# A change to a kernel

A Trainium2 kernel in raw Bass. Each change is traced through the code before it is run; then its result is given, and at the end why.

## The inputs

From the reference program:

~~~python
D_MODEL = 1024
BATCH = 1
SEQ = 512
DEPTH = 1
HEAD_DIM = 64
N_MOBA_HEADS = 6
N_FOX_HEADS = 6
CONV_CH = 256
MOBA_W = N_MOBA_HEADS * HEAD_DIM
FOX_W = N_FOX_HEADS * HEAD_DIM
MIX_W = MOBA_W + FOX_W + CONV_CH
SPLIT_SIZES = [MOBA_W, MOBA_W, MOBA_W, FOX_W, FOX_W, FOX_W, N_FOX_HEADS, CONV_CH, CONV_CH, CONV_CH]
IN_W = int(sum(SPLIT_SIZES))
SPLIT_IDX = [int(v) for v in np.cumsum(SPLIT_SIZES)[:-1]]
MOBA_BLOCK = 256
MOBA_TOPK = 3
MOBA_Q_CHUNK = 32
FOX_Q_BLOCK = 128
CONV_WIDTH = 3
REL_BUCKETS = 32
REL_MAX_DIST = 128
D_FF = -(-8 * D_MODEL // (3 * 256)) * 256
RMS_EPS = 1e-6
kernel_name = "hybrid_moba_fox_shortconv_block"
_drawn_inputs = setup_inputs
def setup_inputs(seed: int = 0) -> dict:
    key = jax.random.key(seed)
    ks = jax.random.split(key, 14)
    f32 = jnp.float32
    nrm = lambda k, shape, s: (jax.random.normal(k, shape, f32) * s).astype(f32)
    return {
        "x": nrm(ks[0], (BATCH, SEQ, D_MODEL), 1.0),
        "w_in": nrm(ks[1], (DEPTH, D_MODEL, IN_W), D_MODEL ** -0.5),
        "b_f": 2.0 + nrm(ks[2], (DEPTH, N_FOX_HEADS), 0.1),
        "conv_w": nrm(ks[3], (DEPTH, CONV_WIDTH, CONV_CH), CONV_WIDTH ** -0.5),
        "w_out": nrm(ks[4], (DEPTH, MIX_W, D_MODEL), MIX_W ** -0.5),
        "rel_bias": nrm(ks[5], (REL_BUCKETS, N_MOBA_HEADS), 0.5),
        "g_pre_mix": 1.0 + nrm(ks[6], (DEPTH, D_MODEL), 0.05),
        "g_post_mix": 1.0 + nrm(ks[7], (DEPTH, D_MODEL), 0.05),
        "g_pre_ffn": 1.0 + nrm(ks[8], (DEPTH, D_MODEL), 0.05),
        "g_post_ffn": 1.0 + nrm(ks[9], (DEPTH, D_MODEL), 0.05),
        "w_gate": nrm(ks[10], (DEPTH, D_MODEL, D_FF), D_MODEL ** -0.5),
        "w_up": nrm(ks[11], (DEPTH, D_MODEL, D_FF), D_MODEL ** -0.5),
        "w_down": nrm(ks[12], (DEPTH, D_FF, D_MODEL), D_FF ** -0.5),
    }
def setup_inputs(seed=0):
    import zlib
    import numpy as np
    out = dict(_drawn_inputs(seed))
    spreads = {}
    factors = {'b_f': 18.787}
    for name, (base, spread) in spreads.items():
        noise = np.random.default_rng([zlib.crc32(name.encode()), seed]).standard_normal(out[name].shape)
        drawn = base * np.exp(spread * noise) if base else spread * noise
        out[name] = __import__('jax').numpy.asarray(drawn.astype(out[name].dtype))
    for name, factor in factors.items():
        out[name] = (out[name] * factor).astype(out[name].dtype)
    return out
~~~

## The kernel

This version passes the check below. Parts that the changes do not touch are left out, as marked.

~~~python
from contextlib import ExitStack
import concourse.bass as bass
from concourse import mybir
ALU = mybir.AluOpType
ACT = mybir.ActivationFunctionType
F32 = mybir.dt.float32
F32R = mybir.dt.float32r
BF16 = mybir.dt.bfloat16
P = 128
SEQ = 512
D = 1024
TT = SEQ // P
KT = D // P
# ... lines 14 to 24 left out
SCALE = DH ** -0.5
# ... lines 26 to 87 left out
    return G != F_GROUP and G < CONV_GROUP and (G if G < 3 else G - 4) % 3 != 2
def finished(g):
    if g < 0:
        return []
    p, s = divmod(g, 8)
    if p < PAIRS - 1:
        return [group(p + 1, j) for j in range(3) if (8 * j + 7) // 3 == s]
    if p == PAIRS - 1:
        return [CONV_GROUP + m for m in range(6) if (8 * m + 7) // 6 == s]
    return []
def splits_at(g):
    if g < 0:
        return []
    p, s = divmod(g, 8)
    if p < PAIRS - 1:
        return [u for at, u in ((0, 3 * p + 5), (1, 3 * p + 6), (5, 3 * p + 7)) if at == s]
    return [3 * PAIRS + 2 + g - 8 * (PAIRS - 1)]
def hybrid_block(nc, x, w_in_units, w_f, b_f, conv_w, w_out, rel_bias, bucket_onehot, g_pre_mix, g_post_mix,
                 g_pre_ffn, g_post_ffn, w_gate_units, w_up_units, w_down, out):
    rel_rows = nc.dram_tensor("rel_rows", (N_MOBA, REL), F32, kind="Internal")
    cum_rows = nc.dram_tensor("cum_rows", (N_FOX, SEQ), F32, kind="Internal")
    x1_rows = nc.dram_tensor("x1_rows", (SEQ, D), F32, kind="Internal")
    with ExitStack() as ctx:
        def sem(name):
            return ctx.enter_context(nc.semaphore(name))
        base = (nc.sbuf_base + 63) // 64 * 64
        KB = 1024
        def at(name, offset, shape, dt=F32):
            return nc.alloc_sbuf_tensor_at(name, shape, dt, offset=base + offset)
        o = 0
        x_sb = at("x_sb", o, [P, TT, D])
        h2_f = [at(f"h2_f{t}", o + 4 * KB * t, [P, KT, P]) for t in range(TT)]; o += 16 * KB
        hn = at("hn", o, [P, 2 * KT * SEQ], F32R)
        hn_hi, hn_lo = (hn[:, KT * SEQ * n:KT * SEQ * (n + 1)].rearrange("p (k n) -> p k n", k=KT) for n in range(2))
        h2_hl = hn[:, :].rearrange("p (k h two n) -> p k h two n", k=KT, h=2, two=2)
        sp_s1, sp_v6, sp_v67, sp_g2, sp_c11 = (at(name, o + (4 * (n // 2) + 2 + n % 2) * KB, [P, HALF])
                                               for n, name in enumerate(("sp_s1", "sp_v6", "sp_v67", "sp_g2",
                                                                         "sp_c11")))
        o += 32 * KB
        cat_hi = at("cat_hi", o, [P, KT, SEQ], F32R)
        cat_lo = at("cat_lo", o + 16 * KB, [P, KT, SEQ], F32R)
        tok_hi = at("tok_hi", o, [P, 4, HK, HALF], F32R)
        tok_f = at("tok_f", o + 16 * KB, [P, 4, HK, HALF])
        tok_lo = at("tok_lo", o + 16 * KB, [P, 4, HK, HALF], F32R)
        o += 32 * KB
        raw = [at(f"raw{n}", o + 4 * KB * n, [P, KT, P]) for n in range(RAW)]; o += 4 * KB * RAW
        w_hi = [at(f"w_hi{n}", o + 8 * KB * n, [P, KT, P], F32R) for n in range(4)]
        w_lo = [at(f"w_lo{n}", o + 8 * KB * n + 4 * KB, [P, KT, P], F32R) for n in range(4)]; o += 32 * KB
        a = o
        v_hl = [at("v_hl0", a, [P, TT, 2, P], F32R), at("v_hl1", a + 56 * KB, [P, TT, 2, P], F32R)]
        o_sum = at("o_sum", a + 60 * KB, [P, SEQ])
        vT = at("vT", a + 6 * KB, [P, SEQ])
        logits = at("logits", a + 8 * KB, [P, 2, SEQ])
        probs = [at("probs0", a + 12 * KB, [P, SEQ]), at("probs1", a + 14 * KB, [P, SEQ])]
        pT_hi = at("pT_hi", a + 16 * KB, [P, TT, SEQ], F32R)
# ... lines 143 to 148 stand in the diff
            q_lh[s] = at(f"q_lh{s}", a + (36 + 12 * s) * KB, [P, 2, SEQ], F32R)
            k_hl[s] = at(f"k_hl{s}", a + (40 + 12 * s) * KB, [P, 2, SEQ], F32R)
        conv_c = at("conv_c", a + 32 * KB, [P, SEQ])
        conv_y = at("conv_y", a + 34 * KB, [P, SEQ])
        conv_o = at("conv_o", a + 36 * KB, [P, SEQ])
        conv_u = at("conv_u", a + 38 * KB, [P, 2 + SEQ])
        bias = at("bias", a + 62 * KB, [P, 2, 2, SEQ])
        ext_at = [a, a + 8 * KB, a + 48 * KB, a + 40 * KB]
        ext_hi = [at(f"ext_hi{n}", ext_at[n], [P, KT, P], F32R) for n in range(4)]
        ext_lo = [at(f"ext_lo{n}", ext_at[n] + 4 * KB, [P, KT, P], F32R) for n in range(4)]
        fst_hi = [at(f"fst_hi{n}", a + (32 - 8 * n) * KB, [P, KT, P], F32R) for n in range(2)]
        fst_lo = [at(f"fst_lo{n}", a + (36 - 8 * n) * KB, [P, KT, P], F32R) for n in range(2)]
        mix_y = at("mix_y", a + 16 * KB, [P, 2, D])
        g_post_mix_b = at("g_post_mix_b", a + 56 * KB, [P, D])
        g_pre_ffn_b = at("g_pre_ffn_b", a + 60 * KB, [P, D])
        mix_sq = at("mix_sq", a + 64 * KB, [P, D])
        act = at("act", a, [P, FT, SEQ])
        silu_g = at("silu_g", a + 59 * KB, [P, 2, SEQ])
        form_hi = [at("form_hi0", 96 * KB, [P, 7, HK, P], F32R), at("form_hi1", 0, [P, 7, HK, P], F32R)]
        form_lo = [at("form_lo0", a + 44 * KB, [P, 7, HK, P], F32R), at("form_lo1", 112 * KB, [P, 7, HK, P], F32R)]
        sum_f = at("sum_f", a + 63 * KB, [P, 4, HK, P])
        down_x = at("down_x", 74 * KB, [P, DK, SEQ])
        down_y = at("down_y", 48 * KB, [P, DK, SEQ])
        down_s = at("down_s", 0, [P, DK, HALF])
        da_hi = [at("da_hi0", 96 * KB, [P, DK, HALF], F32R), at("da_hi1", 16 * KB, [P, DK, HALF], F32R)]
        da_lo = [at("da_lo0", a + 44 * KB, [P, DK, HALF], F32R), at("da_lo1", 27 * KB, [P, DK, HALF], F32R)]
        dw_hi = [at(f"dw_hi{n}", where, [P, 2, SEQ], F32R)
                 for n, where in enumerate((107 * KB, a + 67 * KB, 112 * KB, 120 * KB))]
        dw_lo = [at(f"dw_lo{n}", where, [P, 2, SEQ], F32R)
                 for n, where in enumerate((a + 63 * KB, a + 55 * KB, 116 * KB, 124 * KB))]
        c21 = at("c21", 11 * KB, [P, 2, SEQ])
        c11 = at("c11", 38 * KB, [P, 2, SEQ])
        c12 = at("c12", 42 * KB, [P, 2, SEQ])
        c22 = at("c22", 70 * KB, [P, 2, SEQ])
        x1_sb = at("x1_sb", 48 * KB, [P, TT, D])
        g_post_ffn_b = at("g_post_ffn_b", a + 59 * KB, [P, D])
        ff_sq = at("ff_sq", a + 71 * KB, [P, SEQ])
        o = a + 71 * KB
        up_sb = at("up_sb", o, [P, 2, SEQ])
        probs.append(at("probs2", o, [P, SEQ])); o += 2 * KB
        o_top = at("o_top", o, [DH, SEQ]); o += 2 * KB
        ident = at("ident", o, [P, P]); o += 512
        g_mix_c = at("g_mix_c", o, [P, KT]); o += 32
        conv_w_c = at("conv_w_c", o, [P, 2, 3]); o += 32
        wf_raw = at("wf_raw", o, [P, KT, N_FOX]); o += 192
        wf_hl = at("wf_hl", o, [P, KT, LO_COL + N_FOX], F32R); o += 1216
        eps = at("eps", o, [P, 1]); o += 32
        bf_c = at("bf_c", o, [N_FOX, 1]); o += 32
        relb = at("relb", o, [BUCKETS + 1, N_MOBA]); o += 32
        sumsq = at("sumsq", o, [P, 4, TT]); o += 64
        half_sum = at("half_sum", o, [P, TT, 2]); o += 32
        half_eps = at("half_eps", o, [P, TT]); o += 32
        std = at("std", o, [P, 4, TT]); o += 64
        rstd = at("rstd", o, [P, 4, TT]); o += 64
        neg_max = at("neg_max", o, [P, STEPS]); o += 192
        row_sum = at("row_sum", o, [P, STEPS]); o += 192
        row_inv = at("row_inv", o, [P, STEPS]); o += 192
        assert base + o <= nc.sbuf_usable_end, (base + o, nc.sbuf_usable_end)
        onehot = at("onehot", a + 62 * KB, [BUCKETS + 1, REL])
        rel_row = at("rel_row", a + 65 * KB, [N_MOBA, REL])
        f_one = at("f_one", 56 * KB, [N_FOX, SEQ])
        f_log = at("f_log", 58 * KB, [N_FOX, SEQ])
        f_abs = at("f_abs", 70 * KB, [N_FOX, SEQ])
        f_z = at("f_z", 72 * KB, [N_FOX, SEQ])
        f_cum = at("f_cum", 74 * KB, [N_FOX, SEQ])
        bank = ctx.enter_context(nc.psum_tensor("bank", [P, 8, SEQ], F32))
        x_in = [sem(f"x_in{t}") for t in range(TT)]
        tables_in = sem("tables_in")
        small_in = sem("small_in")
        wf_in = sem("wf_in")
        raw_in = [sem(f"raw_in{n}") for n in range(RAW)]
        bias_in = [sem(f"bias_in{n}") for n in range(2)]
        rel_out = sem("rel_out")
        cum_out = sem("cum_out")
        g_post_mix_in = sem("g_post_mix_in")
        g_pre_ffn_in = sem("g_pre_ffn_in")
        g_ffn_in = sem("g_ffn_in")
        out_done = sem("out_done")
        consts_done = sem("consts_done")
        after_set = sem("after_set")
# ... lines 229 to 234 stand in the diff
        xT_done = sem("xT_done")
        hn_hi_done = sem("hn_hi_done")
        hn_lo_done = sem("hn_lo_done")
        hi_done = sem("hi_done")
        lo_done = sem("lo_done")
        wf_hi_done = sem("wf_hi_done")
        wf_lo_done = sem("wf_lo_done")
        proj_done = sem("proj_done")
        proj_hi = sem("proj_hi")
        proj_read = sem("proj_read")
        swapped = [sem(f"swapped{n}") for n in range(2)]
        vT_done = sem("vT_done")
        v_hi_done = sem("v_hi_done")
        v_lo_done = sem("v_lo_done")
        f_z_part = sem("f_z_part")
        f_z_done = sem("f_z_done")
        f_log_done = sem("f_log_done")
        f_cum_done = sem("f_cum_done")
        s_done = sem("s_done")
        biased = sem("biased")
        masked = sem("masked")
        exp_done = sem("exp_done")
        inv_done = sem("inv_done")
        normed = sem("normed")
        t_done = sem("t_done")
        pT_hi_done = sem("pT_hi_done")
        pT_lo_done = sem("pT_lo_done")
        pv_done = sem("pv_done")
        o_top_done = sem("o_top_done")
        o_summed = sem("o_summed")
        o_hi = sem("o_hi")
        o_lo = sem("o_lo")
        conv_step = sem("conv_step")
        conv_hi = sem("conv_hi")
        conv_lo = sem("conv_lo")
        mix_unit_used = sem("mix_unit_used")
        mix_done = sem("mix_done")
        mix_normed = sem("mix_normed")
        x1_done = sem("x1_done")
        h2_done = sem("h2_done")
        h2T_done = sem("h2T_done")
        h2_hi = sem("h2_hi")
        h2_lo = sem("h2_lo")
        gate_done = sem("gate_done")
        up_done = sem("up_done")
        silu_done = sem("silu_done")
        act_done = sem("act_done")
        down_in = {"x": [sem(f"down_x_in{g}") for g in range(DG)], "y": [sem(f"down_y_in{g}") for g in range(DG)]}
        down_added = {"x": [sem(f"down_x_added{g}") for g in range(DG)],
                      "y": [sem(f"down_y_added{g}") for g in range(DG)]}
        down_sum = sem("down_sum")
        da_hi_done = sem("da_hi_done")
        da_lo_done = sem("da_lo_done")
        dw_hi_done = sem("dw_hi_done")
        dw_lo_done = sem("dw_lo_done")
        dw_used = sem("dw_used")
        down_tile = sem("down_tile")
        kept = sem("kept")
        joined = sem("joined")
        u3_done = sem("u3_done")
        c_scaled = sem("c_scaled")
        half_sq_done = sem("half_sq_done")
        half_eps_done = sem("half_eps_done")
        half_scaled = sem("half_scaled")
        y_done = sem("y_done")
        x1_out = [sem(f"x1_out{t}") for t in range(TT)]
        x1_back = sem("x1_back")
        h2_f_done = sem("h2_f_done")
        tok_sum = sem("tok_sum")
        tok_hi_done = sem("tok_hi_done")
        tok_lo_done = sem("tok_lo_done")
        form_sum = sem("form_sum")
        form_rest_sum = sem("form_rest_sum")
        form_hi_done = sem("form_hi_done")
        form_lo_done = sem("form_lo_done")
        prod = sem("prod")
        s1_done = sem("s1_done")
        p1_done = sem("p1_done")
        c11_kept = sem("c11_kept")
        c11_done = sem("c11_done")
        post = sem("post")
# ... lines 316 to 321 stand in the diff
                          SEQ * n_half:SEQ * (n_half + 1)].rearrange("(k p) n -> p k n", p=P)
        def down_raw(s):
            n, g = divmod(s, DG)
            which, by, count = DOWN_SOURCE[n]
            k0, k1 = DOWN_GROUPS[g]
            return ((down_x, down_y)[which == "y"][:, k0:k1, :], (down_in if by == "in" else down_added)[which][g],
                    16 * count)
        def down_form(n):
            first, second = slice(0, HALF), slice(HALF, SEQ)
            if n == 0:
                return act[:, 0:DK, first]
            if n == 1:
                return act[:, DK:FT, first]
            if n == 6:
                return act[:, DK:FT, second]
            return down_s[:, :, :]
        def raw_count(q):
            return 16 * ((U_GU + 2 * PLAIN + 2 * q) // RAW + 1)
        def h2_part(t, b, part):
            return h2_hl[:, 4 * b:4 * b + 4, t // 2, part, P * (t % 2):P * (t % 2 + 1)]
        def halves_of(u):
            return raw[u][:, :, :].rearrange("p (h k) n -> p h k n", h=2)
        def split_slot(u):
            if U_WOUT <= u < U_GU:
                slot = WOUT_SLOT[u - U_WOUT]
                if isinstance(slot, int):
                    return w_hi[slot], w_lo[slot]
                return ext_hi[int(slot[3])], ext_lo[int(slot[3])]
            if U_GU <= u < U_GU + 2:
                return fst_hi[u - U_GU], fst_lo[u - U_GU]
            return w_hi[u % 4], w_lo[u % 4]
        block = ctx.enter_context(nc.Block())
        @block.sync
        def _(sp):
            def load(u, src, free_value=None):
                if free_value is not None:
                    sp.wait_ge(lo_done, free_value)
                sp.dma_start(raw[u % RAW][:, :, :], src).then_inc(raw_in[u % RAW], 16)
            def unit(w, n):
                return w[n].rearrange("p (k n) -> p k n", n=P)
            def rows(w, k):
                return w[P * k:P * (k + 1), :].rearrange("p (k n) -> p k n", n=P)
            for t in range(TT):
                sp.dma_start(x_sb[:, t, :], x[P * t:P * (t + 1), :]).then_inc(x_in[t], 16)
            load(0, unit(w_in_units, 0))
            sp.dma_start(g_mix_c[:, :], g_pre_mix).then_inc(small_in, 16)
            sp.dma_start(bf_c[:, :], b_f).then_inc(small_in, 16)
            sp.dma_start(conv_w_c[:, :, :], conv_w).then_inc(small_in, 16)
            load(1, unit(w_in_units, 1))
            load(2, unit(w_in_units, 2))
            sp.dma_start(wf_raw[:, :, :], w_f).then_inc(wf_in, 16)
            for u in range(3, U_WOUT):
                load(u, unit(w_in_units, u), u - RAW + 1 if u >= RAW else None)
            for n, k in enumerate(WOUT_ORDER):
                load(U_WOUT + n, rows(w_out, k), U_WOUT + n - RAW + 1)
# ... lines 377 to 413 left out
        def _(pool):
            nc.gpsimd.memset(eps[:, :], EPS).then_inc(consts_done, 1)
# ... lines 416 to 429 left out
            def load_bias(p):
# ... lines 431 to 437 left out
                for h in range(2):
# ... lines 439 to 442 left out
                    pool.dma_start(bias[:, s, h, :], src).then_inc(bias_in[s], 16)
            def mask(p, h, i):
# ... lines 445 to 449 left out
                block_of = bias[:, s, h, P * i:P * (i + 1)]
# ... lines 451 to 460 left out
                    pool.wait_ge(f_cum_done, 1)
                    pool.dma_start(cum_rows.ap(), f_cum[:, :]).then_inc(cum_out, 16)
            for p in range(MOBA_PAIRS, PAIRS):
                for h in range(2):
                    mask(p, h, 3)
                if p + 1 < PAIRS:
                    load_bias(p + 1)
                for i in (2, 1, 0):
                    mask(p, 0, i)
                if p + 1 < PAIRS:
                    swap(p + 1)
                for i in (2, 1, 0):
                    mask(p, 1, i)
            pool.wait_ge(pv_done, 2 * PAIRS)
            pool.wait_ge(biased, STEPS)
            pool.dma_start(g_post_mix_b[:, :], g_post_mix.partition_broadcast(P)).then_inc(g_post_mix_in, 16)
            pool.wait_ge(o_lo, PAIRS)
            pool.dma_start(g_pre_ffn_b[:, :], g_pre_ffn.partition_broadcast(P)).then_inc(g_pre_ffn_in, 16)
            for t in range(TT):
                pool.wait_ge(x1_done, t + 1)
                pool.dma_start(x1_rows.ap()[P * t:P * (t + 1), :], x_sb[:, t, :]).then_inc(x1_out[t], 16)
            def weight_sums(par, read):
                gate, up = raw[2 * par], raw[2 * par + 1]
                pool.wait_ge(raw_in[2 * par], read)
                pool.wait_ge(raw_in[2 * par + 1], read)
                a11 = gate[:, 0:HK, :]
                a21, a22 = up[:, 0:HK, :], up[:, HK:KT, :]
                nc.gpsimd.tensor_tensor(sum_f[:, 0, :, :], a21, a22, ALU.add).then_inc(form_sum, 1)
                nc.gpsimd.tensor_tensor(sum_f[:, 2, :, :], a11, a21, ALU.subtract).then_inc(form_sum, 1)
            with pool.Fori(1, SP_PAIRS // 2) as i:
                for par in range(2):
                    pool.wait_ge(form_lo_done, i * 8 + (4 * par - 4 + H3B + 1))
                    weight_sums(par, i * 16 + raw_count(par))
            pool.wait_ge(act_done, FT)
            pool.dma_start(g_post_ffn_b[:, :], g_post_ffn.partition_broadcast(P)).then_inc(g_ffn_in, 16)
            def add_down(which, f_half, n_half, n, g):
                k0, k1 = DOWN_GROUPS[g]
                dst = (down_x, down_y)[which == "y"]
                pool.wait_ge(dw_lo_done, DG * n + g + 1)
                pool.dma_start(dst[:, k0:k1, :], down_block(f_half, n_half, g), accum_op=ALU.add
                               ).then_inc(down_added[which][g], 16)
            for g in range(DG):
                pool.wait_ge(down_in["y"][g], 16)
                add_down("x", 0, 1, 0, g)
            for g in range(DG):
                add_down("x", 1, 1, 2, g)
            for g in range(DG):
                add_down("x", 1, 0, 3, g)
            for g in range(DG):
                add_down("y", 0, 1, 4, g)
        @block.scalar
        def _(act_e):
            def split(u, value=None):
                hi, _ = split_slot(u)
                v = u if value is None else value
                act_e.wait_ge(raw_in[u % RAW], 16 * (v // RAW + 1) if value is None else value)
# ... lines 517 to 530 stand in the diff
                act_e.wait_ge(xT_done, k + 1)
                nc.scalar.activation(hn_hi[:, k, :], bank[:, XT_BANKS[k], :], ACT.Copy,
                                     scale=g_mix_c[:, k:k + 1]).then_inc(hn_hi_done, 1)
                if k == KT // 2 - 1:
                    split(1)
            split(2)
            act_e.wait_ge(wf_in, 16)
            act_e.wait_ge(consts_done, 4)
            nc.scalar.copy(wf_hl[:, :, 0:N_FOX], wf_raw[:, :, :]).then_inc(wf_hi_done, 1)
            split(3)
            def evac_hi(G):
                if G == F_GROUP or G >= CONV_GROUP:
                    return
                p, j = (0, G) if G < 3 else ((G - 4) // 3 + 1, (G - 4) % 3)
                if j == 2:
                    return
                act_e.wait_ge(proj_done, G + 1)
                if p >= 2 and j == 0:
                    act_e.wait_ge(s_done, 8 * (p - 1))
                dst = (q_hl, k_hl)[j][p % 2]
                for h in range(2):
                    last = nc.scalar.activation(dst[0:DH, h, :], bank[DH * h:DH * (h + 1), PROJ[G % 2], :], ACT.Copy,
                                                scale=SCALE if j == 0 else 1.0)
                last.then_inc(proj_hi, 1)
            def evac_v(p):
                act_e.wait_ge(vT_done, p + 1)
                if p >= 2:
                    act_e.wait_ge(pv_done, 2 * (p - 1))
                nc.scalar.copy(v_hl[p % 2][:, :, :, 0:DH],
                               bank[:, VTBANK, :].rearrange("p (j h d) -> p j h d", j=TT, h=2)).then_inc(v_hi_done, 1)
            def evac_pT(g):
                i = query_tile(g)
                act_e.wait_ge(t_done, g + 1)
                if g >= 4:
                    act_e.wait_ge(pv_done, g // 4)
                nc.scalar.copy(pT_hi[:, 0:i + 1, P * i:P * (i + 1)],
                               bank[:, TBANK[g % 2], 0:P * (i + 1)].rearrange("p (j q) -> p j q", q=P)
                               ).then_inc(pT_hi_done, 1)
            def evac_o_top(head):
                act_e.wait_ge(pv_done, head + 1)
                if head >= 1:
                    act_e.wait_ge(o_summed, head)
                nc.scalar.copy(o_top[:, :], bank[DH:P, OBANK, :]).then_inc(o_top_done, 1)
            def evac_o(p):
                act_e.wait_ge(o_summed, 2 * p + 2)
                nc.scalar.copy(cat_hi[:, p, :], o_sum[:, :]).then_inc(o_hi, 1)
            def forget_log():
                act_e.wait_ge(f_z_done, 2)
                nc.scalar.activation(f_abs[:, :], f_abs[:, :], ACT.Exp, scale=-1.0).then_inc(f_log_done, 1)
                act_e.wait_ge(f_log_done, 1)
                nc.scalar.activation(f_log[:, :], f_abs[:, :], ACT.Ln, bias=1.0).then_inc(f_log_done, 1)
            evac_hi(group(0, 0))
            split(4)
            evac_hi(group(0, 1))
            nc.scalar.preload_act_table_set("natural_log_exp_and_others")
            conv_hi_at = {5: 0, 8: 1}
            for g in range(STEPS + 2):
                p, s = divmod(g, 8)
                if g < STEPS:
# ... lines 590 to 593 left out
                    nc.scalar.activation(probs[g % 3][:, 0:n], logits[:, g % 2, 0:n], ACT.Exp, scale=-1.0,
                                         bias=neg_max[:, g:g + 1], accum_out=row_sum[:, g:g + 1]
# ... lines 596 to 630 left out
            nc.scalar.preload_act_table(ACT.Sqrt)
# ... lines 632 to 639 left out
            for t in range(TT):
# ... lines 641 to 648 left out
                sum_squares(SQ2, t, bank[:, b:b + 2, :].rearrange("p a n -> p (a n)"), mix_sq[:, :])
                act_e.wait_ge(x1_done, t + 1)
                sum_squares(SQ3, t, x_sb[:, t, :], mix_sq[:, :])
# ... lines 652 to 744 left out
                    turn(i * 2 + par, par)
            for q in (LAST_Q - 1, LAST_Q):
                turn(q, q % 2)
            silu_second(LAST_Q, LAST_Q % 2)
            act_e.wait_ge(prod, 7 * SP_PAIRS)
            keep_at = {DG + 4: (0, c11), 3 * DG + 4: (2, c22), 4 * DG + 4: (3, c12)}
            for s in range(2, 4 * DG):
                down_hi(s)
                if s % DG == 3:
                    down_form_hi(s // DG + 1)
                if s in keep_at:
                    keep(*keep_at[s])
            def half_square(n, t, h, src):
                nc.scalar.activation(ff_sq[:, :], src, ACT.Square, accum_out=half_sum[:, t, h:h + 1]
                                     ).then_inc(half_sq_done, 1)
                act_e.wait_ge(half_sq_done, n + 1)
            def first_half(n, t, h, src):
                half_square(n, t, h, src)
                nc.scalar.activation(half_eps[:, t:t + 1], half_sum[:, t, h:h + 1], ACT.Identity, bias=eps[:, :],
                                     scale=1.0 / D).then_inc(half_eps_done, 1)
            def second_half(n, t, h, src):
                half_square(n, t, h, src)
                act_e.wait_ge(half_eps_done, t + 1)
                nc.scalar.activation(std[:, SQ4, t:t + 1], half_sum[:, t, h:h + 1], ACT.Sqrt,
                                     bias=half_eps[:, t:t + 1], scale=1.0 / D).then_inc(std_done, 1)
            act_e.wait_ge(joined, 1)
            for t in range(2):
                first_half(t, t, 0, c11[:, t, :])
            for s in range(4 * DG, 6 * DG + 2):
                down_hi(s)
                if s % DG == 3:
                    down_form_hi(s // DG + 1)
                if s in keep_at:
                    keep(*keep_at[s])
            act_e.wait_ge(joined, 2)
            for t in range(2):
                second_half(2 + t, t, 1, c12[:, t, :])
            for s in range(6 * DG + 2, DOWN_SPLITS):
                down_hi(s)
            for t in range(2):
                act_e.wait_ge(joined, 3 + t)
                first_half(4 + t, 2 + t, 1, c22[:, t, :])
            for t in range(2):
                act_e.wait_ge(down_tile, t + 1)
                second_half(6 + t, 2 + t, 0, bank[:, A_BANK + t, :])
        @block.vector
        def _(dve):
            def split(u, value=None):
                hi, lo = split_slot(u)
                dve.wait_ge(hi_done, u + 1 if value is None else value)
                nc.vector.tensor_tensor(lo[:, :, :], raw[u % RAW][:, :, :], hi[:, :, :],
                                        ALU.subtract).then_inc(lo_done, 1)
            def inverse_std(n, t):
                dve.wait_ge(std_done, norm_no(n, t))
                nc.vector.reciprocal(rstd[:, n, t:t + 1], std[:, n, t:t + 1]).then_inc(rstd_done, 1)
# ... lines 800 to 805 stand in the diff
            dve.wait_ge(rel_done, 1)
            nc.vector.tensor_copy(rel_row[:, 0:SEQ], bank[0:N_MOBA, PROJ[0], :]).then_inc(rel_copied, 1)
            nc.vector.tensor_copy(rel_row[:, SEQ:REL], bank[0:N_MOBA, PROJ[1], 0:REL - SEQ]).then_inc(rel_copied, 1)
            dve.wait_ge(small_in, 48)
            for k in range(KT):
                dve.wait_ge(hn_hi_done, k + 1)
                nc.vector.scalar_tensor_tensor(out=hn_lo[:, k, :], in0=bank[:, XT_BANKS[k], :],
                                               scalar=g_mix_c[:, k:k + 1], in1=hn_hi[:, k, :], op0=ALU.mult,
                                               op1=ALU.subtract).then_inc(hn_lo_done, 1)
                if k == KT // 2 - 1:
                    split(0)
            split(1)
            split(2)
            dve.wait_ge(wf_hi_done, 1)
            nc.vector.tensor_tensor(wf_hl[:, :, LO_COL:LO_COL + N_FOX], wf_raw[:, :, :], wf_hl[:, :, 0:N_FOX],
                                    ALU.subtract).then_inc(wf_lo_done, 1)
            split(3)
            def conv_tail(G):
                c, m = divmod(G - CONV_GROUP, 3)
                src = bank[:, PROJ[G % 2], :]
                dve.wait_ge(proj_done, G + 1)
                if m == 0:
                    dve.wait_ge(s_done, 8 * (PAIRS - 1))
                    nc.vector.memset(conv_u[:, 0:2], 0.0).then_inc(conv_step, 1)
                    nc.vector.tensor_copy(conv_c[:, :], src).then_inc(proj_read, 1)
                elif m == 1:
                    dve.wait_ge(proj_read, G)
                    dve.wait_ge(conv_step, 4 * c + 1)
                    nc.vector.tensor_tensor(conv_u[:, 2:2 + SEQ], src, conv_c[:, :], ALU.mult
                                            ).then_inc(proj_read, 1)
                    dve.wait_ge(proj_read, G + 1)
                    nc.vector.tensor_scalar(conv_y[:, :], conv_u[:, 2:2 + SEQ], conv_w_c[:, c, 2:3], None,
                                            ALU.mult).then_inc(conv_step, 1)
                    for n, tap in enumerate((1, 0)):
                        dve.wait_ge(conv_step, 4 * c + 2 + n)
                        nc.vector.scalar_tensor_tensor(out=conv_y[:, :], in0=conv_u[:, tap:tap + SEQ],
                                                       scalar=conv_w_c[:, c, tap:tap + 1], in1=conv_y[:, :],
                                                       op0=ALU.mult, op1=ALU.add).then_inc(conv_step, 1)
                else:
                    dve.wait_ge(conv_step, 4 * c + 4)
                    if c > 0:
                        dve.wait_ge(conv_lo, c)
                    nc.vector.tensor_tensor(conv_o[:, :], src, conv_y[:, :], ALU.mult).then_inc(proj_read, 1)
            def evac_lo(G):
                if G >= CONV_GROUP:
                    conv_tail(G)
                    return
                p, j = (0, G) if G < 3 else ((G - 4) // 3 + 1, (G - 4) % 3)
                src = bank[:, PROJ[G % 2], :]
                if j == 2:
                    dve.wait_ge(proj_done, G + 1)
# ... lines 857 to 863 stand in the diff
                    dve.wait_ge(proj_hi, 2 * p + j + 1)
                    for h in range(2):
                        last = nc.vector.scalar_tensor_tensor(
                            out=dst[DH:P, h, :], in0=src[DH * h:DH * (h + 1), :], scalar=SCALE if j == 0 else 1.0,
                            in1=dst[0:DH, h, :], op0=ALU.mult, op1=ALU.subtract)
                    last.then_inc(proj_read, 1)
            def forget_z():
                dve.wait_ge(proj_done, F_GROUP + 1)
                f_bank = PROJ[F_GROUP % 2]
                nc.vector.tensor_scalar(f_z[:, :], bank[0:N_FOX, f_bank, :], bf_c[:, :], None, ALU.add
                                        ).then_inc(f_z_part, 1)
                dve.wait_ge(f_z_part, 1)
                nc.vector.tensor_tensor(f_z[:, :], bank[LO_COL:LO_COL + N_FOX, f_bank, :], f_z[:, :], ALU.add
                                        ).then_inc(proj_read, 1)
                dve.wait_ge(proj_read, F_GROUP + 1)
                nc.vector.tensor_scalar(f_abs[:, :], f_z[:, :], -1.0, None, ALU.mult).then_inc(f_z_done, 1)
                dve.wait_ge(f_z_done, 1)
                nc.vector.tensor_tensor(f_abs[:, :], f_z[:, :], f_abs[:, :], ALU.max).then_inc(f_z_done, 1)
            def forget_cum():
                dve.wait_ge(f_log_done, 2)
                nc.vector.scalar_tensor_tensor(out=f_z[:, :], in0=f_z[:, :], scalar=0.0, in1=f_log[:, :],
                                               op0=ALU.min, op1=ALU.subtract).then_inc(f_z_done, 1)
                dve.wait_ge(f_z_done, 3)
                dve.wait_ge(consts_done, 5)
                nc.vector.tensor_tensor_scan(f_cum[:, :], f_one[:, :], f_z[:, :], 0.0, ALU.mult,
                                             ALU.subtract).then_inc(f_cum_done, 1)
            def evac_v(p):
                dve.wait_ge(v_hi_done, p + 1)
                nc.vector.tensor_tensor(v_hl[p % 2][:, :, :, DH:P],
                                        bank[:, VTBANK, :].rearrange("p (j h d) -> p j h d", j=TT, h=2),
                                        v_hl[p % 2][:, :, :, 0:DH], ALU.subtract).then_inc(v_lo_done, 1)
            def evac_pT(g):
                i = query_tile(g)
                dve.wait_ge(pT_hi_done, g + 1)
                nc.vector.tensor_tensor(pT_lo[:, 0:i + 1, P * i:P * (i + 1)],
                                        bank[:, TBANK[g % 2], 0:P * (i + 1)].rearrange("p (j q) -> p j q", q=P),
                                        pT_hi[:, 0:i + 1, P * i:P * (i + 1)], ALU.subtract).then_inc(pT_lo_done, 1)
            def sum_o(head):
                p, h = divmod(head, 2)
                dve.wait_ge(o_top_done, head + 1)
                if h == 0 and p >= 1:
                    dve.wait_ge(o_lo, p)
                nc.vector.tensor_tensor(o_sum[DH * h:DH * (h + 1), :], bank[0:DH, OBANK, :], o_top[:, :],
                                        ALU.add).then_inc(o_summed, 1)
            def evac_o(p):
                dve.wait_ge(o_hi, p + 1)
                nc.vector.tensor_tensor(cat_lo[:, p, :], o_sum[:, :], cat_hi[:, p, :], ALU.subtract
                                        ).then_inc(o_lo, 1)
            evac_lo(group(0, 0))
            evac_lo(group(0, 1))
            evac_lo(group(0, 2))
            split(4)
            forget_z()
            conv_lo_at = {6: 0, 9: 1}
            for g in range(STEPS + 3):
# ... lines 919 to 923 left out
                if g < STEPS:
# ... lines 925 to 931 left out
                    bias_ap = bias[:, p % 2, h, 0:n]
# ... lines 933 to 936 left out
                    nc.vector.tensor_tensor_reduce(
                        out=logits[:, g % 2, 0:n], in0=bank[:, SBANK[g % 2], 0:n], in1=bias_ap,
                        scale=-1.0, scalar=3.0e38, op0=ALU.add, op1=ALU.min,
                        accum_out=neg_max[:, g:g + 1]).then_inc(biased, 1)
# ... lines 941 to 954 left out
                if g < STEPS:
# ... lines 956 to 958 left out
                    nc.vector.tensor_scalar(probs[g % 3][:, 0:n], probs[g % 3][:, 0:n], row_inv[:, g:g + 1], None,
                                            ALU.mult).then_inc(normed, 1)
# ... lines 961 to 993 left out
            def first_sums(par):
# ... lines 995 to 1001 left out
                nc.vector.tensor_tensor(sum_f[:, 0, :, :], up[:, 0:HK, :], up[:, HK:KT, :], ALU.add
# ... lines 1003 to 1015 left out
            for t in range(TT):
# ... lines 1017 to 1031 left out
                nc.vector.scalar_tensor_tensor(out=y, in0=bank[:, b:b + 2, :].rearrange("p a n -> p (a n)"),
                                               scalar=rstd[:, SQ2, t:t + 1], in1=g_post_mix_b[:, :], op0=ALU.mult,
                                               op1=ALU.mult).then_inc(mix_normed, 1)
                dve.wait_ge(mix_normed, t + 1)
                nc.vector.tensor_tensor(x_sb[:, t, :], x_sb[:, t, :], y, ALU.add).then_inc(x1_done, 1)
# ... lines 1037 to 1042 left out
                nc.vector.scalar_tensor_tensor(out=y, in0=x_sb[:, t, :], scalar=rstd[:, SQ3, t:t + 1],
                                               in1=g_pre_ffn_b[:, :], op0=ALU.mult, op1=ALU.mult
# ... lines 1045 to 1051 left out
            def gated(f):
                dve.wait_ge(silu_done, f + 1)
                dve.wait_ge(up_done, f + 1)
                nc.vector.tensor_tensor(act[:, f, :], bank[:, GU_BANKS[f][1], :], silu_g[:, f, :], ALU.mult
# ... lines 1056 to 1067 left out
            def gate_second(q, par):
# ... lines 1069 to 1072 left out
                nc.vector.tensor_tensor(sp_g2[:, :], bank[:, SBANKS[par][3], 0:HALF], sp_v6[:, :], ALU.add
                                        ).then_inc(post, 1)
            def product_of(q, par):
# ... lines 1076 to 1079 left out
                nc.vector.tensor_tensor(dst, up_sb[:, par, :], silu_g[:, par, :], ALU.mult).then_inc(act_done, 1)
            def sum_p1(q, par):
                dve.wait_ge(s1_done, q + 1)
                nc.vector.tensor_tensor(sp_s1[:, :], bank[:, SBANKS[par][0], 0:HALF], sp_s1[:, :], ALU.add
                                        ).then_inc(p1_done, 1)
            def sum_c11(q, par):
                dve.wait_ge(c11_kept, q + 1)
                nc.vector.tensor_tensor(sp_c11[:, :], bank[:, SBANKS[par][0], 0:HALF], sp_c11[:, :], ALU.add
                                        ).then_inc(c11_done, 1)
            def sum_v6(q, par):
                dve.wait_ge(p1_done, q + 1)
                dve.wait_ge(prod, q * 7 + (P6 + 1))
                nc.vector.tensor_tensor(sp_v6[:, :], bank[:, SBANKS[par][1], 0:HALF], sp_s1[:, :], ALU.add
                                        ).then_inc(post, 1)
            def sum_v67(q, par):
                dve.wait_ge(prod, q * 7 + (P7 + 1))
                dve.wait_ge(post, q * 5 + (V6 + 1))
                nc.vector.tensor_tensor(sp_v67[:, :], bank[:, SBANKS[par][2], 0:HALF], sp_v6[:, :], ALU.add
                                        ).then_inc(post, 1)
            def up_second(q, par):
                dve.wait_ge(prod, q * 7 + (P5 + 1))
                dve.wait_ge(post, q * 5 + (V67 + 1))
                nc.vector.tensor_tensor(up_sb[:, par, HALF:SEQ], bank[:, SBANKS[par][3], 0:HALF], sp_v67[:, :],
                                        ALU.add).then_inc(post, 1)
            def up_first(q, par):
                dve.wait_ge(prod, q * 7 + (P4 + 1))
                nc.vector.tensor_tensor(up_sb[:, par, 0:HALF], bank[:, SBANKS[par][2], 0:HALF], sp_v6[:, :],
                                        ALU.add).then_inc(post, 1)
# ... lines 1108 to 1118 left out
            def down_sums(n, part):
# ... lines 1120 to 1127 left out
                in0, in1, op = {2: (a21, a22, ALU.subtract), 3: (down_s[:, :, :], a11, ALU.subtract),
                                4: (down_s[:, :, :], a12, ALU.add), 5: (a11, a21, ALU.subtract)}[n]
# ... lines 1130 to 1188 left out
            for s in range(2, 6 * DG + 2):
# ... lines 1190 to 1195 left out
                if g == 4:
                    if n == 2:
                        join(1, c11, True, ALU.add, 1)
# ... lines 1199 to 1210 left out
            for s in range(6 * DG + 2, DOWN_SPLITS):
# ... lines 1212 to 1214 left out
                nc.vector.tensor_tensor(c[:, t, :], c[:, t, :], g_half[m // 2], ALU.mult).then_inc(c_scaled, 1)
            dve.wait_ge(half_sq_done, 6)
            for t in range(2):
                nc.vector.tensor_tensor(c22[:, t, :], c22[:, t, :], g_half[1], ALU.mult).then_inc(half_scaled, 1)
            dve.wait_ge(x1_back, 16 * TT)
            dve.wait_ge(c_scaled, 4)
            for t in range(2):
                inverse_std(SQ4, t)
                for h, c in enumerate((c11, c12)):
                    nc.vector.scalar_tensor_tensor(out=c[:, t, :], in0=c[:, t, :], scalar=rstd[:, SQ4, t:t + 1],
                                                   in1=x1_sb[:, t, SEQ * h:SEQ * (h + 1)], op0=ALU.mult, op1=ALU.add
                                                   ).then_inc(y_done, 1)
            for t in range(2):
                dve.wait_ge(half_sq_done, 7 + t)
                nc.vector.tensor_tensor(c21[:, t, :], bank[:, A_BANK + t, :], g_half[0], ALU.mult
# ... lines 1230 to 1232 left out
                for h, c in ((1, c22), (0, c21)):
                    nc.vector.scalar_tensor_tensor(out=c[:, t, :], in0=c[:, t, :], scalar=rstd[:, SQ4, 2 + t:3 + t],
                                                   in1=x1_sb[:, 2 + t, SEQ * h:SEQ * (h + 1)], op0=ALU.mult,
                                                   op1=ALU.add).then_inc(y_done, 1)
# ... lines 1237 to 1569 left out
def kernel(x, w_in, b_f, conv_w, w_out, rel_bias, g_pre_mix, g_post_mix, g_pre_ffn, g_post_ffn, w_gate, w_up,
# ... lines 1571 to 1585 left out
    arrays = {
# ... lines 1587 to 1595 left out
        "g_post_mix": np.asarray(g_post_mix).reshape(D),
        "g_pre_ffn": np.asarray(g_pre_ffn).reshape(D),
        "g_post_ffn": np.asarray(g_post_ffn).reshape(D),
# ... lines 1599 to 1608 left out
    out = nc.dram_tensor("out", (SEQ, D), F32, kind="ExternalOutput").ap()
    hybrid_block(nc, *args, out)
    r = run_bass_kernel_spmd(nc, [ins], core_ids=[0])
    return r.results[0]["out"].reshape(1, SEQ, D)
~~~

## The check

Each version is built for the chip and then run in the instruction-level simulator with its race detector on. The run must end, and the outputs must be finite and agree with the reference within bounds. A version can fail by a data race, a semaphore race, a deadlock, NaN or inf, wrong values, a read of memory that it has not written, or a refusal by the build. The simulator fills memory that was never written with NaN and refuses most reads of bytes that still belong to an earlier tile.

## Change 1, to the kernel above

~~~diff
--- before.py
+++ after.py
@@ -143,6 +143,7 @@
         pT_lo = at("pT_lo", a + 24 * KB, [P, TT, SEQ], F32R)
         xn = at("xn", a + 16 * KB, [P, TT, D])
         squares = at("squares", a, [P, D])
+        last_squares = at("last_squares", a + 4 * KB, [P, D])
         q_hl, q_lh, k_hl = [None] * 2, [None] * 2, [None] * 2
         for s in range(2):
             q_hl[s] = at(f"q_hl{s}", a + (32 + 12 * s) * KB, [P, 2, SEQ], F32R)
@@ -229,6 +230,7 @@
         rel_done = sem("rel_done")
         rel_copied = sem("rel_copied")
         sq_done = sem("sq_done")
+        last_sq_done = sem("last_sq_done")
         std_done = sem("std_done")
         rstd_done = sem("rstd_done")
         xn_done = sem("xn_done")
@@ -316,6 +318,8 @@
         SQ1, SQ2, SQ3, SQ4 = range(4)
         def norm_no(n, t):
             return {SQ1: t + 1, SQ2: TT + 2 * t + 1, SQ3: TT + 2 * t + 2, SQ4: 3 * TT + t + 1}[n]
+        def sq_no(n, t):
+            return norm_no(n, t) - (1 if n != SQ1 else 0)
         def down_block(f_half, n_half, g):
             k0, k1 = DOWN_GROUPS[g]
             return w_down[P * (DK * f_half + k0):P * (DK * f_half + k1),
@@ -517,14 +521,19 @@
                 nc.scalar.copy(hi[:, :, :], raw[u % RAW][:, :, :]).then_inc(hi_done, 1)
             def sum_squares(n, t, src, junk):
                 nc.scalar.activation(junk, src, ACT.Square, accum_out=sumsq[:, n, t:t + 1]).then_inc(sq_done, 1)
-                act_e.wait_ge(sq_done, norm_no(n, t))
+                act_e.wait_ge(sq_done, sq_no(n, t))
                 nc.scalar.activation(std[:, n, t:t + 1], sumsq[:, n, t:t + 1], ACT.Sqrt, bias=eps[:, :],
                                      scale=1.0 / D).then_inc(std_done, 1)
             nc.scalar.preload_act_table(ACT.Sqrt)
             act_e.wait_ge(consts_done, 1)
             for t in range(TT):
-                act_e.wait_ge(x_in[t], 16)
-                sum_squares(SQ1, t, x_sb[:, t, :], squares[:, :])
+                if t == TT - 1:
+                    act_e.wait_ge(last_sq_done, 1)
+                    nc.scalar.activation(std[:, SQ1, t:t + 1], sumsq[:, SQ1, t:t + 1], ACT.Sqrt, bias=eps[:, :],
+                                         scale=1.0 / D).then_inc(std_done, 1)
+                else:
+                    act_e.wait_ge(x_in[t], 16)
+                    sum_squares(SQ1, t, x_sb[:, t, :], squares[:, :])
             split(0)
             act_e.wait_ge(small_in, 48)
             for k in range(KT):
@@ -800,6 +809,11 @@
                 dve.wait_ge(rstd_done, norm_no(n, t))
             nc.vector.memset(relb[BUCKETS:BUCKETS + 1, :], MASKED).then_inc(after_set, 1)
             for t in range(TT):
+                if t == TT - 2:
+                    dve.wait_ge(x_in[TT - 1], 16)
+                    nc.vector.tensor_tensor_reduce(
+                        out=last_squares[:, :], in0=x_sb[:, TT - 1, :], in1=x_sb[:, TT - 1, :], scale=1.0, scalar=0.0,
+                        op0=ALU.mult, op1=ALU.add, accum_out=sumsq[:, SQ1, TT - 1:TT]).then_inc(last_sq_done, 1)
                 inverse_std(SQ1, t)
                 nc.vector.tensor_scalar(xn[:, t, :], x_sb[:, t, :], rstd[:, SQ1, t:t + 1], None,
                                         ALU.mult).then_inc(xn_done, 1)
@@ -857,7 +871,7 @@
                     if p >= 1:
                         dve.wait_ge(vT_done, p)
                     else:
-                        dve.wait_ge(sq_done, TT)
+                        dve.wait_ge(sq_done, TT - 1)
                     nc.vector.tensor_copy(vT[:, :], src).then_inc(proj_read, 1)
                 else:
                     dst = (q_hl, k_hl)[j][p % 2]
~~~

### Trace

1. The hunks in order.
 - A new name `last_squares`, [P, D] F32, at `a + 4 * KB`.
 - A new semaphore `last_sq_done`.
 - A new helper `sq_no`, which is `norm_no` less 1 for everything but SQ1.
 - In the scalar stream, `sum_squares` waits on `sq_no` instead of `norm_no`. For t = 3 of SQ1 the Square is gone; a wait on `last_sq_done` and the Sqrt remain.
 - In the vector stream, before `inverse_std(SQ1, 2)`, there is a wait on `x_in[3]` and a `tensor_tensor_reduce` into `last_squares` and `sumsq[:, 0, 3:4]`.
 - In `evac_lo`, the wait `sq_done, TT` becomes `sq_done, TT - 1`.

2. Bytes of `last_squares`. [128, 1024] F32 is 4096 bytes per partition, so it covers a+4 KB to a+8 KB.
 - `squares` is a to a+4 KB: they abut without overlap. `v_hl0` is 4·2·128·4 = 4096 bytes, also a to a+4 KB.
 - `logits` starts at a+8 KB and `xn` covers a+16 to a+32 KB: both clear.
 - `vT` is a+6 to a+8 KB, 2048 bytes: it overlaps the upper half of `last_squares`.
 - `ext_lo[0]` (a+4 to a+8 KB) and `act` (from a) overlap too, but belong to the output projection and the FFN.
 - No allocation grows past `o`, because this is an alias inside an existing region, so no space sum is needed.

3. Is the `vT` overlap a write-after-write race? `last_squares` is written by VectorE, and `vT` is first written by VectorE in `evac_lo(group(0, 2))`. Queue order alone is not taken as enough. The chain is: the reduce does `.then_inc(last_sq_done, 1)`; ScalarE does `act_e.wait_ge(last_sq_done, 1)`, then Sqrt with `.then_inc(std_done, 1)`. For t = 3, VectorE's `inverse_std` does `dve.wait_ge(std_done, norm_no(n, t))` with value 4. The fourth `std_done` is exactly that Sqrt, so VectorE has observed the reduce's completion before it goes on to the projections and `vT`. Closed by the `std_done` wait. The same wait covers the later users `ext_lo[0]` and `act`, since they come after attention work that depends on the normalised rows.

4. Who waits for `sq_done`, and with what count? ScalarE increments it for t = 0, 1, 2 of SQ1: 1, 2, 3, and `sq_no(SQ1, t)` gives 1, 2, 3. Then SQ2 and SQ3 alternate per t.
 - SQ2, t=0: the fourth increment; `norm_no` = 5, less 1 = 4.
 - SQ3, t=0: fifth; 6 − 1 = 5.
 - SQ2, t=2: eighth; 9 − 1 = 8.
 - SQ3, t=3: eleventh; 12 − 1 = 11.
 Every wait equals the number of increments up to the instruction just before it. SQ4 uses `half_sq_done`, so `sq_no` is never asked for it.

5. Does `evac_lo` still get its count? `dve.wait_ge(sq_done, TT - 1)` asks for 3, which is the total before the output projection; the old 4 would have waited for an SQ2 increment far later. Is any protection lost? The dropped Square wrote `squares`, and ScalarE no longer does so for t = 3; its last write to `squares` is the third increment, which this wait still covers. Omitted lines could hold another `sq_done` wait; none is printed, and nothing can be concluded about it.

6. `std_done` and `rstd_done` counts. ScalarE still gives one `std_done` per t in the order 0, 1, 2, 3, then SQ2 and SQ3, so `norm_no` remains right for both: 1 to 4, then 5 onward.

7. Can the two streams wait on each other in a circle? ScalarE: `consts_done`, x_in[0], Square, wait 1, Sqrt; the same for 1 and 2; then it stops for `last_sq_done`. VectorE: t = 0 needs `std_done` 1, t = 1 needs 2, and both come from ScalarE without any VectorE input. At t = 2, VectorE waits for `x_in[3]`, a load issued at the head of the sync queue with no wait in front. It then runs the reduce, which releases ScalarE. After that it waits for `std_done` 3, given by ScalarE's own t = 2 work. At t = 3 it waits for 4, which ScalarE gives after `last_sq_done`. No cycle.

8. Is the input written before the read? `x_sb[:, 3, :]` comes from the DMA that increments `x_in[3]` by 16, and VectorE waits for 16, the full count that the Trainium skill's DMA page requires before data is known to have landed. `x_in[3]` has a single increment, so no other one can satisfy the wait. The later overwrite of `x_sb[:, 3, :]` is in the residual addition, after attention; the chain of step 3 already places the reduce's completion before that.

9. Is the value right? The passing call has `scale=-1.0, scalar=3.0e38, op0=ALU.add, op1=ALU.min`, feeding `neg_max` as the bias of an Exp with `scale=-1.0`. That fits out = scale·(in0 op0 in1), with `scalar` seeding the `op1` fold. Under that reading the new call gives x·x, folded by add from 0.0: the sum of squares over 1024 columns, what `accum_out` of Square gave. Sqrt then uses the same `scale=1.0 / D` and `bias=eps`; `consts_done` 1 has been waited for before the loop. All in fp32, so the change of summation order is at rounding level.

10. Is the operand form legal? Both inputs are the same SBUF range, start partition 0, so the different-quadrant hang in the Trainium skill's VectorE page does not apply: is_A needs two start quadrants. Output and accumulator are fp32 in SBUF, and no PSUM is involved. `last_squares` is never read, so its contents matter to nobody.

11. The accumulator column: ScalarE writes `sumsq[:, 0, 0..2]`, VectorE writes column 3, four separate bytes per partition. ScalarE's Sqrt reads column 3 only after `last_sq_done`, which is attached to the reduce itself. Nobody else writes column 3 of row SQ1. Neighbours on VectorE: before the reduce, `tensor_scalar` for t = 1 writes `xn`; after it, the reciprocal reads `std` column 2. Neither shares bytes with the reduce apart from reads of different `x_sb` rows.

12. ScalarE lost its wait on `x_in[3]`. Does it read `x_sb[:, 3, :]` without it? Its next such read is `sum_squares(SQ3, 3, ...)`, behind `act_e.wait_ge(x1_done, t + 1)`. VectorE's own `xn` for t = 3 follows its direct wait on `x_in[3]`. Closed.

13. Weighing. The counts of `sq_done`, the lost Square and the cross-engine handshake all balance. The riskiest new access is the reduce's write of a+4 to a+8 KB under the later `vT`; it closes on `dve.wait_ge(std_done, norm_no(n, t))` at value 4, which only ScalarE's Sqrt behind `last_sq_done` can supply. What remains is an unprinted `sq_done` wait, of which there is no sign. The forecast is that the version passes.

Verdict before the run: it passes the check (chance of passing: 91 in 100).

### Result

The version passed the check. It also gave the right result on a Trainium2 chip.

## Why change 1 passed

A near version deadlocked:

~~~text
DeadlockException: Deadlock detected!
simulate(): machine quiescent with 48 timeline(s) still parked — deadlock:
  core 0 I-1619: parked on SemWait { wait: SyncWait { sync_type: semaphore, id: 123, ant_name: Some("sq_done"), wait_mode: sem_ge_imm, wait_value: Some(4), wait_reg: None }, receive_overhead_ns: 7 }
  core 0 I-195: parked on SemWait { wait: SyncWait { sync_type: semaphore, id: 132, ant_name: Some("lo_done"), wait_mode: sem_ge_imm, wait_value: Some(5), wait_reg: None }, receive_overhead_ns: 0 }
[cut]
~~~

From that version to this one:

~~~diff
--- before.py
+++ after.py
@@ -872,5 +872,5 @@
                         dve.wait_ge(vT_done, p)
                     else:
-                        dve.wait_ge(sq_done, TT)
+                        dve.wait_ge(sq_done, TT - 1)
                     nc.vector.tensor_copy(vT[:, :], src).then_inc(proj_read, 1)
                 else:
~~~

The easiest place to break is the count of `sq_done`. ScalarE now does only three `ACT.Square` instructions in the first norm, because the fourth sum comes from VectorE's `tensor_tensor_reduce`, which increments `last_sq_done` instead. The next `sq_done` increments come from SQ2, in the output projection, far downstream of the value projection.

`evac_lo` for `group(0, 2)` must therefore ask for at most `TT - 1` = 3, and `dve.wait_ge(sq_done, TT - 1)` does.

The near version kept `dve.wait_ge(sq_done, TT)`. Its message shows an instruction parked on `sq_done` with value 4, which is that wait. VectorE then never reaches `split(4)`, the fifth split, so `lo_done` stays at 4. The other printed instruction, parked on `lo_done` 5, is likely a raw-buffer load behind it. SQ2 depends on that blocked work, so the cycle is closed. The rule comes from the code and is confirmed by the message: a wait's count must be reachable from increments that do not depend on the wait.

The aliasing of `vT` on the upper half of `last_squares` is ordered by `std_done` value 4, which ScalarE gives only after `last_sq_done`.

The trace in hindsight. The forecast was right, and step 5 decided it: the old value 4 "would have waited for an SQ2 increment far later", which the near version's deadlock bears out. Step 4's counts recompute: 1 to 3 for SQ1, then 4 and 5, 8, and 11 for the last SQ3. Step 3's chain through `last_sq_done` and `std_done` holds.



Step 9 inferred the fold and the seed of `tensor_tensor_reduce` from the other call; the right result in the simulator and on the chip supports that reading. Step 5 left open an unprinted `sq_done` wait; the pass settles that none blocks the program.

To carry over. When a producer moves to another engine and another semaphore, recount every wait on the old semaphore, including waits in other streams that used its total as a guard. A count left one too high may be met only by later work that the wait itself blocks.
